# A change to a kernel

A Trainium2 kernel in raw Bass. Each change is traced through the code before it is run; then its result is given, and at the end why.

## The inputs

From the reference program:

~~~python
D_MODEL = 1024
BATCH = 1
SEQ = 128
DEPTH = 2
DEC_BATCH = 1
DEC_SEQ = 256
PAST_LEN = 128
GRID_W = 64
MLA_HEADS = 8
QK_NOPE_DIM = 64
QK_ROPE_DIM = 32
QK_HEAD_DIM = QK_NOPE_DIM + QK_ROPE_DIM
V_HEAD_DIM = 64
KV_LORA_RANK = 256
MLA_WIDTH = MLA_HEADS * V_HEAD_DIM
RET_HEADS = 4
RET_DK = 128
RET_DV = 128
RET_CHUNK = 128
RET_WIDTH = RET_HEADS * RET_DV
MIX_WIDTH = MLA_WIDTH + RET_WIDTH
IN_SIZES = (MLA_HEADS * QK_HEAD_DIM, KV_LORA_RANK, QK_ROPE_DIM,
            RET_HEADS * RET_DK, RET_HEADS * RET_DK, RET_HEADS * RET_DV, RET_WIDTH)
IN_COLS = sum(IN_SIZES)
D_FF = 2816
N_EXPERTS = 8
TOP_K = 2
EXPERT_FF = 1408
N_DENSE = (DEPTH + 1) // 2
N_MOE = DEPTH // 2
Q_BLOCK = 128
ROPE_BASE = 10000.0
EPS = 1e-6
kernel_name = "hybrid_mla_retention_diffusion_step"
~~~

The reference program's inputs, by name, type and shape:

~~~text
x_prompt: float32 [1, 128, 1024]
x_sample: float32 [1, 256, 1024]
cache_ckv: float32 [1, 2, 128, 256]
cache_krope: float32 [1, 2, 128, 32]
state_ret: float32 [1, 2, 2, 4, 128, 128]
c: float32 [1, 1024]
c_ctx: float32 [1024]
attn_norm: float32 [2, 1024]
ffn_norm: float32 [2, 1024]
w_ada: float32 [2, 1024, 6144]
b_ada: float32 [2, 6144]
w_in: float32 [2, 1024, 3104]
kv_norm: float32 [2, 256]
w_ukv: float32 [2, 256, 1024]
q_norm: float32 [2, 96]
k_norm: float32 [2, 96]
decay_logit: float32 [2, 2, 4]
w_out: float32 [2, 1024, 1024]
w_ffn_gate: float32 [1, 1024, 2816]
w_ffn_up: float32 [1, 1024, 2816]
w_ffn_down: float32 [1, 2816, 1024]
w_router: float32 [1, 1024, 8]
w_exp_gate: float32 [1, 8, 1024, 1408]
w_exp_up: float32 [1, 8, 1024, 1408]
w_exp_down: float32 [1, 8, 1408, 1024]
~~~

## The kernel

This version passes the check below. Parts that the changes do not touch are left out, as marked.

~~~python
import concourse.bass as bass
from concourse import mybir
from contextlib import ExitStack
P = 128
D = 1024
DK = D // P
NT = 3
TOK = NT * P
KIND = (0, 1, 1)
DEPTH = 2
HEADS, NOPE, ROPE = 8, 64, 32
HD = NOPE + ROPE
VD = 64
LORA = 256
RH, RD = 4, 128
Q, CKV, KRP, QR, KR, VR, GG = 0, 768, 1024, 1056, 1568, 2080, 2592
# ... lines 17 to 21 left out
RING = 3
BLK = 256
ADA_COLS = 2048
ADA_UNITS = 6 * D // ADA_COLS
# ... lines 26 to 49 left out
def hybrid_step(nc, x_prompt, x_sample, cache_ckv, cache_krope, state_ret, c, c_ctx, attn_norm, ffn_norm,
# ... lines 51 to 59 left out
    def add(kind, src, size, shape, free=None):
# ... lines 61 to 73 left out
    with sems:
# ... lines 75 to 80 left out
        IN, UKV, OUT = {}, {}, {}
# ... lines 82 to 85 left out
        for l in range(DEPTH):
# ... lines 87 to 100 left out
            if l == 0:
                DN, DM = len(chunks), n_split
# ... lines 103 to 116 left out
        bias_loaded, modrow_made, mod_stored, mod_loaded = sem("bias_loaded"), sem("modrow_made"), sem("mod_stored"), sem("mod_loaded")
# ... lines 118 to 126 left out
        sc_psum, sc_masked, st_psum, st_made, state_stored = (sem(n) for n in (
            "sc_psum", "sc_masked", "st_psum", "st_made", "state_stored"))
        ro_psum, ro_sq, ro_ss, ro_rstd, ro_made = (sem(n) for n in ("ro_psum", "ro_sq", "ro_ss", "ro_rstd", "ro_made"))
        ckvc_loaded, tail_made, tail_ss, tail_eps, v_made, sqk_made, ckvT_psum, ckvT_hi, ckvT_made = (sem(n) for n in (
# ... lines 131 to 134 left out
        s_psum, negmax, exp_made, pT_psum, pT_made, pv_psum, a_made = (sem(n) for n in (
            "s_psum", "negmax", "exp_made", "pT_psum", "pT_made", "pv_psum", "a_made"))
        mT_psum, mT_hi, mT_made, x1_made = sem("mT_psum"), sem("mT_hi"), sem("mT_made"), sem("x1_made")
        gate_silu, act_made, acth_made, actl_made, x2_made = (sem(n) for n in (
# ... lines 139 to 152 left out
        def sb(name, shape, dt=f32, where=None):
            return (where or mem).enter_context(nc.sbuf_tensor(name, shape, dt))
        with mem:
# ... lines 156 to 167 left out
            stat = sb("stat", [P, 64])
            pstat = sb("pstat", [P, 128])
# ... lines 170 to 180 left out
            ident = cst("ident")
# ... lines 182 to 193 left out
            for l in range(DEPTH):
                with ExitStack() as ph:
                    proj = sb(f"proj{l}", [P, NT, IN_COLS], f32, ph)
                    m = {"proj": proj, "sqk": nw[:].rearrange("p (b h e) -> p b h e", b=2, h=HEADS)}
                    with ExitStack() as a:
                        m["hTh"] = sb(f"hTh{l}", [P, DK, TOK], f32r, a)
                        m["hTl"] = sb(f"hTl{l}", [P, DK, TOK], f32r, a)
                        m["htok"] = sb(f"htok{l}", [P, NT, D], f32, a)
# ... lines 202 to 212 stand in the diff
                        m["v"] = sb(f"v{l}", [P, 4, HEADS, VD], f32, a)
                        m["qT"] = sb(f"qT{l}", [HD, HEADS, TOK], f32, a)
                        with ExitStack() as b:
                            m["cTh"] = sb(f"cTh{l}", [P, 2, 512], f32r, b)
                            m["cTl"] = sb(f"cTl{l}", [P, 2, 512], f32r, b)
# ... lines 218 to 225 left out
            ffn = {}
# ... lines 227 to 291 left out
            def expert_hi(act, s, r, k, static=False):
                expert_wait(act, r, k)
                if static:
                    act.wait_ge(*splits[MM + k - RING]["free"])
                elif k < RING:
                    act.wait_ge(ed_done, ED * r + k + 1)
                else:
                    act.wait_ge(*expert_free(r, k - RING))
                z = e_size(k)
                s.activation(whi[:, k % RING, 0:z], mraw(k % MRING)[:, 0:z], ACT.Copy).then_inc(hi_made, 1)
            def expert_lo(dve, v, r, k):
                dve.wait_ge(hi_made, MM + EK * r + k + 1)
                z = e_size(k)
                v.tensor_tensor(wlo[:, k % RING, 0:z], mraw(k % MRING)[:, 0:z], whi[:, k % RING, 0:z].bitcast(f32),
                                ALU.subtract).then_inc(lo_made, 1)
            def expert_free(r, k):
                if k < KD - 1:
                    return (eu_done, EG * r + k // 2 + 1) if k % 2 else (eg_done, EJ * r + k // 2 + 1)
                if k == KD - 1:
# ... lines 311 to 318 stand in the diff
                for b in range(2):
                    act.wait_ge(gath_psum, 2 * r + b + 1)
                    s.activation(moe["xtok"][:, 512 * b:512 * (b + 1)], psum[2 * b][:], ACT.Copy).then_inc(xtok_made, 1)
            def act_turn(act, s, r):
                for b in range(2):
                    act.wait_ge(xT_psum, 2 * r + b + 1)
                    s.activation(moe["xeh"][:, 4 * b:4 * b + 4, :],
                                 psum[1 + 2 * b][:].rearrange("p (c i) -> p c i", c=4), ACT.Copy).then_inc(xe_hi, 1)
            def make_act_expert(act, s):
                def eT(r, j):
                    act.wait_ge(eT_psum, EJ * r + j + 1)
                    w = min(2, EF - 2 * j)
                    s.activation(moe["eTh"][:, 2 * j:2 * j + w, :],
                                 psum[4 + j % 2][:, 0:P * w].rearrange("p (c i) -> p c i", c=w), ACT.Copy).then_inc(eT_hi, 1)
                def body(r, more):
                    s.activation(moe["warm"][:], half[:, 0:1], ACT.Silu)
                    for j in range(EJ):
# ... lines 336 to 344 left out
                        if j == EG - 1:
                            act.wait_ge(pickT_psum, r + 1)
                            s.activation(moe["pickT"][:], psum[3][:, 0:TOK].rearrange("p (t i) -> p t i", t=NT),
                                         ACT.Copy).then_inc(pickT_made, 1)
                            s.activation(moe["gw"][:], psum[3][:, TOK:TOK + 1], ACT.Copy).then_inc(pickT_made, 1)
# ... lines 350 to 386 left out
            def dve_moe(dve, v, link, barrier):
# ... lines 388 to 393 stand in the diff
                    last = v.max(R[:, 2, t, :], R[:, 0, t, :])
                link(last)
                for t in range(NT):
                    last = v.max_index(moe["ix"][:, t, :], R[:, 2, t, :], R[:, 0, t, :])
# ... lines 398 to 403 stand in the diff
                link(v.tensor_tensor(R[:, 5, :, 1:2], R[:, 5, :, 0:1], R[:, 1, :, 0:1], ALU.mult))
# ... lines 405 to 409 left out
                                               ALU.is_equal, ALU.mult)
# ... lines 411 to 416 stand in the diff
                for cc in range(1 + CHUNKS_OVER):
# ... lines 418 to 425 left out
                barrier()
# ... lines 427 to 435 left out
                def gather(r):
                    for b in range(2):
                        dve.wait_ge(xe_hi, 2 * r + b + 1)
                        v.tensor_tensor(moe["xel"][:, 4 * b:4 * b + 4, :], psum[1 + 2 * b][:].rearrange("p (c i) -> p c i", c=4),
                                        moe["xeh"][:, 4 * b:4 * b + 4, :].bitcast(f32), ALU.subtract).then_inc(xe_made, 1)
                def eT(r, j):
                    dve.wait_ge(eT_hi, EJ * r + j + 1)
                    w = min(2, EF - 2 * j)
                    v.tensor_tensor(moe["eTl"][:, 2 * j:2 * j + w, :], psum[4 + j % 2][:, 0:P * w].rearrange("p (c i) -> p c i", c=w),
                                    moe["eTh"][:, 2 * j:2 * j + w, :].bitcast(f32), ALU.subtract).then_inc(eT_made, 1)
# ... lines 446 to 729 left out
            def _(pool):
# ... lines 731 to 737 left out
                def barrier():
                    phase[0] += 1
                    g.drain().then_inc(pool_phase, 1)
                    for s in (pe_phase, act_phase, dve_phase):
                        pool.wait_ge(s, phase[0])
# ... lines 743 to 747 left out
                def load_bias(u):
                    l, k = divmod(u, ADA_UNITS)
                    src = b_ada[l, ADA_COLS * k:ADA_COLS * (k + 1)].rearrange("(j c) -> j c", j=4)
# ... lines 751 to 777 left out
                def rstd(dst, src, scale, ready, val, out):
                    pool.wait_ge(ready, val)
                    link(g.tensor_scalar(src, src, scale, EPS, ALU.mult, ALU.add))
                    w = src.shape[-1]
                    g.tensor_tensor(dst, src, half[:, 0:w], ALU.pow).then_inc(out, 1)
# ... lines 783 to 805 left out
                for l in range(DEPTH):
# ... lines 807 to 827 left out
                    for kt in range(4):
                        src = kpe[:] if kt == 1 else proj[:, (0, 1, 1, 2)[kt], KRP:KRP + ROPE]
# ... lines 830 to 834 left out
                    g.tensor_scalar(pstat[:, 28:32], stat[:, 56:60], 1.0 / HD, EPS, ALU.mult, ALU.add).then_inc(tail_eps, 1)
# ... lines 836 to 843 left out
                    for part, pos in ((QR, 7), (KR, 9)):
                        pool.wait_ge(proj_made, NB * NT * l + NT * pos)
# ... lines 846 to 881 stand in the diff
                    g.dma_start(dst, x[:, t, :]).then_inc(y_stored, 16)
                pool.wait_ge(y_stored, 16 * NT)
                pool.wait_ge(cache_stored, 32 * DEPTH)
                pool.wait_ge(state_stored, 32 * DEPTH)
            @block.scalar
            def _(act):
# ... lines 888 to 890 left out
                def barrier():
                    phase[0] += 1
                    s.drain().then_inc(act_phase, 1)
                    for q in (pe_phase, pool_phase, dve_phase):
                        act.wait_ge(q, phase[0])
                def split_to(m):
                    while nxt[0] <= m and nxt[0] < len(splits):
                        q = splits[nxt[0]]
                        raw_wait(act, q["n"])
                        if pre_free(q["m"]):
                            act.wait_ge(*pre_free(q["m"]))
                        z = q["size"]
                        s.activation(whi[:, q["m"] % RING, 0:z], raw[:, q["n"] % RING, 0:z], ACT.Copy).then_inc(hi_made, 1)
                        nxt[0] += 1
# ... lines 905 to 916 left out
                def norm(n, m):
                    for t in range(NT):
                        if n == 3:
                            act.wait_ge(htok_made, NT * n + t + 1)
                            s.activation(moe["hth"][:, t, :], m["htok"][:, t, :], ACT.Copy).then_inc(hth_made, 1)
                        act.wait_ge(hT_psum, NT * n + t + 1)
                        for b in range(2):
                            s.activation(m["hTh"][:, 4 * b:4 * b + 4, P * t:P * (t + 1)],
                                         psum[2 * t + b][:].rearrange("p (c i) -> p c i", c=4), ACT.Copy)\
                                .then_inc(hT_hi_made, 1)
# ... lines 927 to 933 left out
                for l in range(DEPTH):
# ... lines 935 to 937 left out
                    for p in range(NB):
# ... lines 939 to 944 left out
                        if p == 1:
                            act.wait_ge(proj_made, NB * NT * l + NT * 2)
                            for t in range(NT):
                                if t:
                                    act.wait_ge(ckv_ss, NT * l + t)
                                s.activation(m["sq"][:, 0:LORA], proj[:, t, CKV:CKV + LORA], ACT.Square,
                                             accum_out=stat[:, 8 + t:9 + t]).then_inc(ckv_ss, 1)
# ... lines 952 to 956 left out
                        if p == 2:
                            act.wait_ge(ckvc_loaded, 32 * (l + 1))
                            for kt in range(4):
                                src = kpe[:] if kt == 1 else proj[:, (0, 1, 1, 2)[kt], KRP:KRP + ROPE]
# ... lines 961 to 971 left out
                    barrier()
                    for t in range(NT):
                        act.wait_ge(rT_psum, 2 * NT * l + 2 * t + 1)
                        s.activation(m["qrT"][:, t], psum[2 * t][:].rearrange("p (h i) -> p h i", h=RH), ACT.Copy).then_inc(rT_made, 1)
                    for t in range(NT):
                        s.activation(proj[:, t, GG:GG + 512], proj[:, t, GG:GG + 512], ACT.Silu).then_inc(silu_g, 1)
# ... lines 978 to 992 stand in the diff
                        for hb in range(2):
                            act.wait_ge(ukv_psum, 8 * l + 2 * kt + hb + 1)
                            src = psum[UKV_BANK[kt] + hb][:].rearrange("p (h e) -> p h e", h=4)
                            s.activation(m["sqk"][:, kt % 2, 4 * hb:4 * hb + 4, :], src[:, :, 0:NOPE], ACT.Square).then_inc(sqk_made, 1)
                            s.activation(m["v"][:, kt, 4 * hb:4 * hb + 4, :], src[:, :, NOPE:NOPE + VD], ACT.Copy).then_inc(v_made, 1)
# ... lines 998 to 1003 left out
                    for u in range(24):
# ... lines 1005 to 1008 left out
# ... lines 1009 to 1015 stand in the diff
                            s.activation(m["mTh"][:, 4 * b:4 * b + 4, P * t:P * (t + 1)],
                                         psum[2 * t + b][:].rearrange("p (c i) -> p c i", c=4), ACT.Copy).then_inc(mT_hi, 1)
                    split_to(OUT[l, 3]["m"] + (2 if l == 0 else 0))
# ... lines 1019 to 1028 stand in the diff
                            n0, m0 = DN + off, DM + off
                            raw_wait(act, n0, it)
                            act.wait_ge(*dense_free(off, it))
                            s.activation(whi[:, m0 % RING, :], raw[:, n0 % RING, :], ACT.Copy).then_inc(hi_made, 1)
                        def dense_evac(i, par):
                            for ft in range(2):
                                act.wait_ge(gate_done, 2 * i + ft + 1)
                                s.activation(ffn["sg"][:, ft, :], psum[6][:, 0:TOK], ACT.Silu).then_inc(gate_silu, 1)
                                act.wait_ge(act_made, 2 * i + ft + 1)
                                s.activation(ffn["acth"][:, par, ft, :], ffn["act"][:, ft, :], ACT.Copy).then_inc(acth_made, 1)
                        dense_evac(0, 0)
                        with act.Fori(0, (DENSE - 1) // 2) as b:
                            for h in range(2):
# ... lines 1042 to 1044 left out
                                dense_evac(2 * b + (h + 1), (h + 1) % 2)
# ... lines 1046 to 1057 stand in the diff
                        act_expert = make_act_expert(act, s)
# ... lines 1059 to 1065 left out
            def _(dve):
# ... lines 1067 to 1074 left out
                def barrier():
                    phase[0] += 1
                    v.drain().then_inc(dve_phase, 1)
                    for q in (pe_phase, pool_phase, act_phase):
                        dve.wait_ge(q, phase[0])
                def split_to(m):
                    while nxt[0] <= m and nxt[0] < len(splits):
                        q = splits[nxt[0]]
                        dve.wait_ge(hi_made, q["m"] + 1)
                        z = q["size"]
                        v.tensor_tensor(wlo[:, q["m"] % RING, 0:z], raw[:, q["n"] % RING, 0:z],
                                        whi[:, q["m"] % RING, 0:z].bitcast(f32), ALU.subtract).then_inc(lo_made, 1)
                        nxt[0] += 1
# ... lines 1088 to 1094 left out
                def make_modrow(u):
                    dve.wait_ge(ada_used, DK * (u + 1))
                    dve.wait_ge(bias_loaded, 64 * (u + 1))
                    if u > 1:
                        dve.wait_ge(mod_stored, 16 * (u - 1))
                    elif u == 1:
                        dve.wait_ge(spread_psum, 8)
                    v.tensor_tensor(modrow[:], psum[6 + u % 2][:], brow[:], ALU.add).then_inc(modrow_made, 1)
# ... lines 1103 to 1108 left out
                def norm(n, m, between=None):
                    def scale(t):
                        h = m["htok"][:, t, :]
                        dve.wait_ge(rstd_made, NT * n + t + 1)
                        if n == 0:
                            dve.wait_ge(shift_made, 4 if t else 2)
                        link(v.scalar_tensor_tensor(out=h, in0=x[:, t, :], scalar=pstat[:, t:t + 1],
                                                    in1=modsb[:, KIND[t], 1, :], op0=ALU.mult, op1=ALU.mult))
                        v.tensor_tensor(h, h, modsb[:, KIND[t], 0, :], ALU.add).then_inc(htok_made, 1)
                    def low(t):
                        if n == 3:
                            dve.wait_ge(hth_made, t + 1)
                            v.tensor_tensor(moe["htl"][:, t, :], m["htok"][:, t, :], moe["hth"][:, t, :].bitcast(f32),
                                            ALU.subtract).then_inc(htl_made, 1)
                        for b in range(2):
                            dve.wait_ge(hT_hi_made, 2 * NT * n + 2 * t + b + 1)
                            c = slice(4 * b, 4 * b + 4)
                            v.tensor_tensor(m["hTl"][:, c, P * t:P * (t + 1)],
                                            psum[2 * t + b][:].rearrange("p (c i) -> p c i", c=4),
                                            m["hTh"][:, c, P * t:P * (t + 1)].bitcast(f32), ALU.subtract).then_inc(hT_made, 1)
                    scale(0)
                    scale(1)
                    low(0)
                    scale(2)
                    if between:
                        between()
                    low(1)
                    low(2)
# ... lines 1137 to 1145 left out
                dve.wait_ge(const_loaded, 16)
# ... lines 1147 to 1153 stand in the diff
                    def rows(name):
                        return cst(name).rearrange("p (d i) -> p d i", d=2).unsqueeze(2).to_broadcast([P, 2, RH, P])
                    v.tensor_scalar(dec[:, 1, :], lgl, float(P), None, ALU.mult)
                    v.tensor_tensor(dec[:, 0, :].rearrange("p (d h) -> p d h", d=2), lgl.rearrange("p (d h) -> p d h", d=2),
                                    cst("kexp").unsqueeze(2).to_broadcast([P, 2, RH]), ALU.mult)
# ... lines 1159 to 1163 left out
                    for p in range(NB):
# ... lines 1165 to 1188 left out
                        if 8 <= p < 8 + NT:
                            t = p - 8
                            src = proj[:, t, Q:Q + HEADS * HD].rearrange("p (h d) -> p h d", h=HEADS)
                            dve.wait_ge(qk_rstd, 7 * l + t + 1)
                            link(v.tensor_tensor(src, src, pstat[:, 32 + 8 * t:40 + 8 * t].unsqueeze(2).to_broadcast([P, HEADS, HD]), ALU.mult))
                            v.tensor_tensor(src, src, wrow[:, LORA:LORA + HD].unsqueeze(1).to_broadcast([P, HEADS, HD]),
                                            ALU.mult).then_inc(qk_made, 1)
# ... lines 1196 to 1202 stand in the diff
                        v.tensor_tensor(m["kd"][:, i], kr, dec[:, 0, RH * d:RH * (d + 1)].unsqueeze(2).to_broadcast([P, RH, RD]),
                                        ALU.mult).then_inc(kd_made, 1)
                    for t in range(NT):
                        dve.wait_ge(rT_psum, 2 * NT * l + 2 * t + 2)
                        v.tensor_scalar(m["krT"][:, t], psum[2 * t + 1][:].rearrange("p (h i) -> p h i", h=RH), RD ** -0.5, None,
# ... lines 1208 to 1211 left out
                                v.tensor_tensor(m["qd"][:, 2 * (t - 1) + d], m["qrT"][:, t], qdec[:, d], ALU.mult).then_inc(qd_made, 1)
# ... lines 1213 to 1218 stand in the diff
                        up = psum[3 + i % 3][:].rearrange("p (h e) -> p h e", h=RH)
                        if i < 2:
                            v.tensor_copy(m["st"][:, i], up).then_inc(st_made, 1)
                        else:
                            d = i - 2
                            link(v.tensor_tensor(S1[:, d], S0[:, d], dec[:, 1, RH * d:RH * (d + 1)].unsqueeze(2).to_broadcast([P, RH, RD]), ALU.mult))
                            v.tensor_tensor(S1[:, d], S1[:, d], up, ALU.add).then_inc(st_made, 1)
# ... lines 1226 to 1231 stand in the diff
                        link(v.tensor_tensor(dst, psum[t][:].rearrange("p (h e) -> p h e", h=RH),
                                             pstat[:, 16 + 4 * t:20 + 4 * t].unsqueeze(2).to_broadcast([P, RH, RD]), ALU.mult))
# ... lines 1234 to 1240 stand in the diff
                    def key_scale(kt):
                        dve.wait_ge(qk_rstd, 7 * l + NT + kt + 1)
                        r = pstat[:, 56 + 8 * kt:64 + 8 * kt]
                        for hb in range(2):
                            v.tensor_tensor(m["kcat"][kt][:, 4 * hb:4 * hb + 4, 0:NOPE],
                                            psum[UKV_BANK[kt] + hb][:].rearrange("p (h e) -> p h e", h=4)[:, :, 0:NOPE],
# ... lines 1247 to 1249 left out
                    def head_evac(i):
# ... lines 1251 to 1260 stand in the diff
                            head_evac(kt)
# ... lines 1262 to 1269 left out
                    def row_max(u):
                        nk = P if u < HEADS else 3 * P
                        dve.wait_ge(s_psum, 24 * l + u + 1)
                        v.tensor_reduce(stat[:, 32 + u:33 + u], psum[SCORE_BANK[u % 3]][:, 0:nk], axis=AX.X, op=ALU.max, negate=True)\
                            .then_inc(negmax, 1)
                    def divide(t):
# ... lines 1276 to 1279 left out
                        v.tensor_tensor(proj[:, t, Q:Q + 512].rearrange("p (h e) -> p h e", h=HEADS),
                                        psum[4 + t % 2][:].rearrange("p (h e) -> p h e", h=HEADS),
                                        pstat[:, o:o + 8].unsqueeze(2).to_broadcast([P, HEADS, VD]), ALU.mult).then_inc(a_made, 1)
# ... lines 1283 to 1294 left out
                    divide(NT - 1)
# ... lines 1296 to 1302 stand in the diff
                            c = slice(4 * b, 4 * b + 4)
                            v.tensor_tensor(m["mTl"][:, c, P * t:P * (t + 1)], psum[2 * t + b][:].rearrange("p (c i) -> p c i", c=4),
                                            m["mTh"][:, c, P * t:P * (t + 1)].bitcast(f32), ALU.subtract).then_inc(mT_made, 1)
                    make_scale(2 * l + 1)
                    dve.wait_ge(gate_loaded, 32 * (2 * l + 1))
                    for j in range(4):
                        split_to(OUT[l, j]["m"] + 2 if l == 0 else min(OUT[l, j]["m"] + 2, MM - 1))
                        for t in range(NT):
# ... lines 1311 to 1313 left out
                            if n >= 2:
# ... lines 1315 to 1327 stand in the diff
                            dve.wait_ge(hi_made, m0 + 1 + 3 * it)
                            v.tensor_tensor(wlo[:, m0 % RING, :], raw[:, n0 % RING, :], whi[:, m0 % RING, :].bitcast(f32),
                                            ALU.subtract).then_inc(lo_made, 1)
                        def dense_evac(i, par):
                            for ft in range(2):
                                dve.wait_ge(gate_silu, 2 * i + ft + 1)
                                dve.wait_ge(up_done, 2 * i + ft + 1)
                                v.tensor_tensor(ffn["act"][:, ft, :], psum[7][:, 0:TOK], ffn["sg"][:, ft, :], ALU.mult).then_inc(act_made, 1)
                                dve.wait_ge(acth_made, 2 * i + ft + 1)
                                v.tensor_tensor(ffn["actl"][:, par, ft, :], ffn["act"][:, ft, :],
                                                ffn["acth"][:, par, ft, :].bitcast(f32), ALU.subtract).then_inc(actl_made, 1)
# ... lines 1339 to 1346 left out
                        nxt[0] = DM + 3 * DENSE
# ... lines 1348 to 1354 stand in the diff
                                dve.wait_ge(down_done, DENSE + 1)
                                cs = slice(512 * hf, 512 * (hf + 1))
# ... lines 1357 to 1364 stand in the diff
            def _(pe):
# ... lines 1366 to 1368 left out
                def barrier():
                    phase[0] += 1
                    nc.tensor.drain().then_inc(pe_phase, 1)
                    for q in (act_phase, pool_phase, dve_phase):
                        pe.wait_ge(q, phase[0])
# ... lines 1374 to 1377 left out
                def ada_chunk():
# ... lines 1379 to 1382 left out
                    if k == 0 and u >= 2:
                        pe.wait_ge(modrow_made, u - 1)
# ... lines 1385 to 1389 left out
                def norm(n, m):
                    for t in range(NT):
                        pe.wait_ge(htok_made, NT * n + t + 1)
                        for c_ in range(DK):
                            last = nc.tensor.transpose(psum[2 * t + c_ // 4][:, P * (c_ % 4):P * (c_ % 4 + 1)],
                                                       m["htok"][:, t, P * c_:P * (c_ + 1)], ident)
                        last.then_inc(hT_psum, 1)
# ... lines 1397 to 1407 left out
                for l in range(DEPTH):
# ... lines 1409 to 1443 left out
                    for i, t in enumerate((0, 0, 1, 2)):
                        pe.wait_ge(kd_made, 4 * l + i + 1)
                        if i == 3:
                            pe.wait_ge(st_made, 4 * l + 1)
# ... lines 1448 to 1452 left out
                    for t in range(NT):
                        pe.wait_ge(sc_masked, NT * l + t + 1)
                        if t == 1:
                            pe.wait_ge(st_made, 4 * (l + 1))
                        for h in range(RH):
                            o = psum[t][:, P * h:P * (h + 1)]
                            last = mm(o, m["at"][:, t, h, :], proj[:, t, VR + RD * h:VR + RD * (h + 1)], start=True, stop=(t == 0))
                            if t:
                                sf, sb_ = (S0, S1) if t == 1 else (S1, S0)
# ... lines 1462 to 1475 stand in the diff
                    wh = whi[:, q["m"] % RING, :].rearrange("p (k n) -> p k n", n=1024)
# ... lines 1477 to 1483 stand in the diff
                            if i not in (0, 4, 6):
                                pe.wait_ge((headT_lo, headT_hi)[hb], 7 * l + (4 if i == 5 else i))
                            for h in range(4):
                                hh = 4 * hb + h
                                src = m["kcat"][i - NT][:, hh, :] if i >= NT else proj[:, i, Q + HD * hh:Q + HD * (hh + 1)]
                                last = nc.tensor.transpose(psum[HEAD_BANK[i] + hb][0:HD, P * h:P * (h + 1)], src, ident)
                            last.then_inc(hT2_psum, 1)
# ... lines 1491 to 1496 stand in the diff
                        for hb in range(2):
                            for k in range(2):
                                cs = slice(512 * hb, 512 * (hb + 1))
                                last = mm3(psum[UKV_BANK[kt] + hb][:], m["cTh"][:, k, ts], m["cTl"][:, k, ts],
# ... lines 1501 to 1509 left out
                    def scores(u):
                        t, h = divmod(u, HEADS)
                        k0, nk = (0, P) if t == 0 else (P, 3 * P)
                        mm(psum[SCORE_BANK[u % 3]][:, 0:nk], m["qT"][:, h, P * t:P * (t + 1)], kT[:, h, k0:k0 + nk], start=True, stop=True)\
                            .then_inc(s_psum, 1)
                    def values(u):
# ... lines 1516 to 1518 left out
                        if h == 0 and t == 2:
                            pe.wait_ge(a_made, 3 * l + 1)
# ... lines 1521 to 1527 left out
                    for u in range(24):
                        n = 1 if u < HEADS else 3
                        pe.wait_ge(exp_made, 24 * l + u + 1)
                        for i in range(n):
                            last = nc.tensor.transpose(psum[2 + u % 2][:, P * i:P * (i + 1)], proj[:, u % 3, KR + P * i:KR + P * (i + 1)], ident)
# ... lines 1533 to 1536 left out
                            ada_chunk()
# ... lines 1538 to 1545 stand in the diff
                        last.then_inc(mT_psum, 1)
                    for j in range(4):
# ... lines 1548 to 1551 left out
                        for t in range(NT):
                            if j == 0:
                                pe.wait_ge(mT_made, 2 * NT * l + 2 * (t + 1))
                            if j >= 2:
                                pe.wait_ge(x1_made, 12 * l + 3 * (j - 2) + t + 1)
                            ts = slice(P * t, P * (t + 1))
                            for k in range(DK):
# ... lines 1559 to 1569 stand in the diff
        "b_ada", "w_in", "kv_norm", "w_ukv", "q_norm", "k_norm", "decay_logit", "w_out", "w_ffn_gate", "w_ffn_up",
# ... lines 1571 to 1629 left out
~~~

## The check

Each version is built for the chip and then run in the instruction-level simulator with its race detector on. The run must end, and the outputs must be finite and agree with the reference within bounds. A version can fail by a data race, a semaphore race, a deadlock, NaN or inf, wrong values, a read of memory that it has not written, or a refusal by the build. The simulator fills memory that was never written with NaN and refuses most reads of bytes that still belong to an earlier tile. The race detector takes semaphore waits and drains, with what follows from them, as order. Queue order serves between TensorE's matmuls and transposes, except in the row-tile case below; on another engine it does not order a compute instruction's write after an earlier compute instruction's read, whatever the distance. It also counts as data races, when nothing orders them, two engines on one PSUM bank and 32-partition quadrant, reads included; two matmuls from different row tiles of one tiling mode into one bank and quadrant; and two Pool instructions in which different Q7 cores both read or both write the same 16 partitions, the cores being counted from each operand's start partition. A wait on an engine's compute instruction covers its earlier compute instructions. Most reads of SBUF or PSUM bytes last written under another tensor's name are refused, padding included.

## Change 1, to the kernel above

~~~diff
--- before.py
+++ after.py
@@ -202,11 +202,11 @@
                         m["rt"] = m["htok"][:, 1, :].rearrange("p (b n) -> p b n", b=2)
                         m["sq"] = m["htok"][:, 2, 0:HEADS * HD]
                     with ExitStack() as a:
+                        m["at"] = sb(f"at{l}", [P, NT, RH, P], f32, a)
                         m["qrT"] = sb(f"qrT{l}", [P, NT, RH, P], f32, a)
                         m["krT"] = sb(f"krT{l}", [P, NT, RH, P], f32, a)
                         m["kd"] = sb(f"kd{l}", [P, 4, RH, P], f32, a)
                         m["qd"] = sb(f"qd{l}", [P, 4, RH, P], f32, a)
-                        m["at"] = sb(f"at{l}", [P, NT, RH, P], f32, a)
                         m["st"] = sb(f"st{l}", [P, 2, RH, P], f32, a)
                     with ExitStack() as a:
                         m["k3"] = sb(f"keys3{l}", [P, HEADS, HD], f32, a)
@@ -311,8 +311,9 @@
                     return (eg_done, EJ * (r + 1))
                 return (ed_done, ED * r + (k - KD) + 1 + RING)
             SPREAD_BANK = (0, 1, 2, 3, 4, 5, 7, 6)
-            HEAD_BANK = (0, 0, 0, 0, 4, 0, 2)
-            UKV_BANK = (2, 4, 6, 2)
+            HEAD_BANK = (0, 0, 0, 0, 2, 0, 4)
+            UKV_BANK = (4, 2, 6, 4)
+            CKV_BANK = (6, 7)
             SCORE_BANK = (0, 1, 6)
             SCATTER_AT = ((0,), (1,), (2,), (3,), (4, 5), ())
             def act_gather(act, s, r):
@@ -388,6 +389,7 @@
                 R = moe["r"]
                 dve.wait_ge(wr_hi, 1)
                 v.tensor_tensor(moe["wrl"][:], moe["wr"][:], moe["wrh"][:].bitcast(f32), ALU.subtract).then_inc(wr_made, 1)
+                expert_lo(dve, v, 0, 0)
                 dve.wait_ge(lg_psum, 1)
                 link(v.tensor_copy(R[:, 0], psum[0][:, 0:NT * 8].rearrange("p (t e) -> p t e", t=NT)))
                 for t in range(NT):
@@ -398,6 +400,7 @@
                 link(last)
                 v.tensor_copy(R[:, 3], moe["ix"][:])
                 v.tensor_tensor(R[:, 1, :, 0:1], R[:, 2, :, 1:2], R[:, 2, :, 0:1], ALU.subtract).then_inc(route_made, 1)
+                expert_lo(dve, v, 0, 1)
                 dve.wait_ge(lg_exp, 1)
                 link(v.tensor_scalar(R[:, 4, :, 0:1], R[:, 1, :, 0:1], 1.0, None, ALU.add))
                 link(v.reciprocal(R[:, 5, :, 0:1], R[:, 4, :, 0:1]))
@@ -411,6 +414,7 @@
                 link(last)
                 v.tensor_tensor(moe["cmb"][:], R[:, 8], R[:, 9], ALU.add)
                 v.tensor_tensor(R[:, 10], R[:, 6], R[:, 7], ALU.add).then_inc(route_made, 1)
+                expert_lo(dve, v, 0, 2)
                 dve.wait_ge(rank_psum, 1)
                 link(v.tensor_scalar(R[:, 11], psum[1][:, 0:NT * 8].rearrange("p (t e) -> p t e", t=NT), 1.0, None, ALU.add))
                 link(v.tensor_tensor(R[:, 11], R[:, 11], R[:, 10], ALU.mult))
@@ -846,36 +850,37 @@
                         for t in (1, 2):
                             v = proj[:, t, part:part + RH * RD].rearrange("p (h d) -> p h d", h=RH)
                             rope(v, "cosr", "sinr", t, RH, RD, m["rt"], link)
+                    barrier()
                     store_mod(ADA_UNITS * l + 1)
+                    for t in range(NT):
+                        rstd(pstat[:, 16 + 4 * t:20 + 4 * t], stat[:, 16 + 4 * t:20 + 4 * t], 1.0 / RD, ro_ss,
+                             NT * l + t + 1, ro_rstd)
+                    pool.wait_ge(st_made, 4 * l + 2)
+                    for d in range(2):
+                        g.dma_start(new_state[0, l, d].rearrange("h d e -> d h e"), m["st"][:, d]).then_inc(state_stored, 16)
                     load_gate(l, 0)
                     store_mod(ADA_UNITS * l + 2)
-                    barrier()
-                    for t in range(NT):
-                        rstd(pstat[:, 16 + 4 * t:20 + 4 * t], stat[:, 16 + 4 * t:20 + 4 * t], 1.0 / RD, ro_ss,
-                             NT * l + t + 1, ro_rstd)
-                    barrier()
-                    for d in range(2):
-                        g.dma_start(new_state[0, l, d].rearrange("h d e -> d h e"), m["st"][:, d]).then_inc(state_stored, 16)
                     for kt in range(4):
                         o = 56 + 8 * kt
                         pool.wait_ge(qk_ss, 7 * l + 3 + kt + 1)
                         link(g.tensor_scalar(pstat[:, o:o + 8], pstat[:, o:o + 8], 1.0 / HD, pstat[:, 28 + kt:29 + kt], ALU.mult, ALU.add))
                         g.tensor_tensor(pstat[:, o:o + 8], pstat[:, o:o + 8], half[:], ALU.pow).then_inc(qk_rstd, 1)
                     pool.wait_ge(state_stored, 32 * (l + 1))
-                    barrier()
+                    pool.wait_ge(s_psum, 24 * (l + 1))
                     load_sb(2 * l + 1)
                     if l == 0:
                         store_mod(ADA_UNITS)
                     norm_rstd(2 * l + 1)
-                    barrier()
                     load_gate(l, 1)
                     if l == 1:
+                        pool.wait_ge(x1_made, 24)
                         g.dma_start(moe["wr"][:], w_router[0].rearrange("(k p) n -> p k n", p=P)).then_inc(wr_loaded, 16)
                     if l == 0:
                         pool.wait_ge(htok_made, NT * 2)
                         load_sb(2)
                         norm_rstd(2)
-                    barrier()
+                    else:
+                        barrier()
                 for t in range(NT):
                     pool.wait_ge(x2_made, NT + t + 1)
                     dst = y_prompt[0] if t == 0 else y_sample[0, P * (t - 1):P * t, :]
@@ -978,15 +983,15 @@
                     for t in range(NT):
                         act.wait_ge(ro_psum, NT * l + t + 1)
                         s.activation(m["at"][:, t].rearrange("p h i -> p (h i)"), psum[t][:], ACT.Square).then_inc(ro_sq, 1)
-                    barrier()
                     for b in range(2):
                         act.wait_ge(ckvT_psum, 2 * l + b + 1)
                         s.activation(m["cTh"][:, :, 256 * b:256 * (b + 1)],
-                                     psum[b][:].rearrange("p (k i) -> p k i", k=2), ACT.Copy).then_inc(ckvT_hi, 1)
+                                     psum[CKV_BANK[b]][:].rearrange("p (k i) -> p k i", k=2), ACT.Copy).then_inc(ckvT_hi, 1)
                     def head_evac(i):
                         act.wait_ge(hT2_psum, 14 * l + 2 * i + 1)
                         dst = m["qT"][:, 0:4, P * i:P * (i + 1)] if i < NT else kT[:, 0:4, P * (i - NT):P * (i - NT + 1)]
                         s.activation(dst, psum[HEAD_BANK[i]][0:HD, :].rearrange("p (h i) -> p h i", h=4), ACT.Copy).then_inc(headT_lo, 1)
+                    act.wait_ge(ro_ss, NT * (l + 1))
                     for kt in range(4):
                         if kt >= 2:
                             act.wait_ge(qk_ss, 7 * l + 3 + kt - 1)
@@ -1009,7 +1014,6 @@
                         s.activation(proj[:, u % 3, KR:KR + nk], psum[SCORE_BANK[u % 3]][:, 0:nk], ACT.Exp,
                                      bias=stat[:, 32 + u:33 + u], accum_out=pstat[:, 96 + u:97 + u]).then_inc(exp_made, 1)
                     split_to(OUT[l, 0]["m"] + 1)
-                    barrier()
                     for t in range(NT):
                         act.wait_ge(mT_psum, NT * l + t + 1)
                         for b in range(2):
@@ -1019,10 +1023,6 @@
                     squares(2 * l + 1, (ffn, moe)[l], lambda t: (x1_made, 12 * l + 9 + t + 1))
                     if l == 0:
                         split_to(DM + 2)
-                    if l == 1:
-                        for k in range(RING):
-                            expert_hi(act, s, 0, k, static=True)
-                    barrier()
                     norm(2 * l + 1, (ffn, moe)[l])
                     if l == 0:
                         def dense_split(off, it):
@@ -1046,12 +1046,14 @@
                                 dense_split(5, i)
                         nxt[0] = DM + 3 * DENSE
                         split_to(IN[1, 0]["m"] + 1)
+                        act.wait_ge(state_stored, 32)
                         squares(2, mix[1], lambda t: (x2_made, t + 1))
                         split_to(IN[1, 0]["m"] + 2)
-                        barrier()
                     else:
                         act.wait_ge(wr_loaded, 16)
                         s.activation(moe["wrh"][:], moe["wr"][:], ACT.Copy).then_inc(wr_hi, 1)
+                        for k in range(RING):
+                            expert_hi(act, s, 0, k, static=True)
                         act.wait_ge(route_made, 1)
                         s.activation(moe["r"][:, 1, :, 0:1], moe["r"][:, 1, :, 0:1], ACT.Exp).then_inc(lg_exp, 1)
                         barrier()
@@ -1147,7 +1149,7 @@
                 for l in range(DEPTH):
                     m = mix[l]
                     proj = m["proj"]
-                    norm(2 * l, m, lambda: split_to(IN[l, 0]["m"] + 1))
+                    norm(2 * l, m, lambda: split_to(IN[l, 0]["m"] + (1, 2)[l]))
                     dve.wait_ge(htok_made, NT * (2 * l + 1))
                     lgl = lg[:, l, :]
                     lgb = lgl.rearrange("p (d h) -> p d h", d=2).unsqueeze(3).to_broadcast([P, 2, RH, P])
@@ -1196,7 +1198,6 @@
                         if p == 7:
                             make_modrow(ADA_UNITS * l + 1)
                     split_to(UKV[l]["m"])
-                    make_modrow(ADA_UNITS * l + 2)
                     barrier()
                     for i, (t, d) in enumerate(((0, 0), (0, 1), (1, 0), (2, 1))):
                         kr = proj[:, t, KR:KR + RH * RD].rearrange("p (h e) -> p h e", h=RH)
@@ -1213,6 +1214,7 @@
                     for t in range(NT):
                         dve.wait_ge(sc_psum, NT * l + t + 1)
                         v.tensor_tensor(m["at"][:, t], psum[t][:].rearrange("p (h i) -> p h i", h=RH), maskT, ALU.mult).then_inc(sc_masked, 1)
+                    make_modrow(ADA_UNITS * l + 2)
                     dve.wait_ge(s0_loaded, 16 * (l + 1))
                     for i in range(4):
                         dve.wait_ge(st_psum, 4 * l + i + 1)
@@ -1226,6 +1228,10 @@
                     for t in range(NT):
                         dve.wait_ge(ro_sq, NT * l + t + 1)
                         v.tensor_reduce(stat[:, 16 + 4 * t:20 + 4 * t], m["at"][:, t], axis=AX.X, op=ALU.add).then_inc(ro_ss, 1)
+                    for b in range(2):
+                        dve.wait_ge(ckvT_hi, 2 * l + b + 1)
+                        v.tensor_tensor(m["cTl"][:, :, 256 * b:256 * (b + 1)], psum[CKV_BANK[b]][:].rearrange("p (k i) -> p k i", k=2),
+                                        m["cTh"][:, :, 256 * b:256 * (b + 1)].bitcast(f32), ALU.subtract).then_inc(ckvT_made, 1)
                     for t in range(NT):
                         dve.wait_ge(ro_rstd, NT * l + t + 1)
                         dst = proj[:, t, QR:QR + RH * RD].rearrange("p (h e) -> p h e", h=RH)
@@ -1234,7 +1240,6 @@
                         dve.wait_ge(silu_g, NT * l + t + 1)
                         v.tensor_tensor(proj[:, t, QR:QR + 512], proj[:, t, QR:QR + 512], proj[:, t, GG:GG + 512],
                                         ALU.mult).then_inc(ro_made, 1)
-                    barrier()
                     def key_ss(kt):
                         dve.wait_ge(sqk_made, 8 * l + 2 * kt + 2)
                         v.tensor_reduce(pstat[:, 56 + 8 * kt:64 + 8 * kt], m["sqk"][:, kt % 2], axis=AX.X, op=ALU.add).then_inc(qk_ss, 1)
@@ -1251,10 +1256,6 @@
                         dve.wait_ge(hT2_psum, 14 * l + 2 * i + 2)
                         dst = m["qT"][:, 4:8, P * i:P * (i + 1)] if i < NT else kT[:, 4:8, P * (i - NT):P * (i - NT + 1)]
                         v.tensor_copy(dst, psum[HEAD_BANK[i] + 1][0:HD, :].rearrange("p (h i) -> p h i", h=4)).then_inc(headT_hi, 1)
-                    for b in range(2):
-                        dve.wait_ge(ckvT_hi, 2 * l + b + 1)
-                        v.tensor_tensor(m["cTl"][:, :, 256 * b:256 * (b + 1)], psum[b][:].rearrange("p (k i) -> p k i", k=2),
-                                        m["cTh"][:, :, 256 * b:256 * (b + 1)].bitcast(f32), ALU.subtract).then_inc(ckvT_made, 1)
                     for kt in range(4):
                         key_ss(kt)
                         if kt < NT:
@@ -1296,7 +1297,6 @@
                     if l == 0:
                         make_modrow(ADA_UNITS)
                     split_to(OUT[l, 0]["m"] + 1)
-                    barrier()
                     for t in range(NT):
                         for b in range(2):
                             dve.wait_ge(mT_hi, 2 * NT * l + 2 * t + b + 1)
@@ -1315,13 +1315,7 @@
                                 dve.wait_ge(x1_made, 12 * l + n - 1)
                             link(v.tensor_tensor(m["tmp"][:, n % 2, :], psum[3 * (j % 2) + t][:, 0:BLK], modg[:, KIND[t], cs], ALU.mult))
                             v.tensor_tensor(x[:, t, cs], x[:, t, cs], m["tmp"][:, n % 2, :], ALU.add).then_inc(x1_made, 1)
-                    if l == 0:
-                        split_to(DM + 2)
-                    else:
-                        for k in range(RING):
-                            expert_lo(dve, v, 0, k)
-                    barrier()
-                    norm(2 * l + 1, (ffn, moe)[l])
+                    norm(2 * l + 1, (ffn, moe)[l], lambda: split_to(DM + 2) if l == 0 else None)
                     if l == 0:
                         def dense_split(off, it):
                             n0, m0 = DN + off, DM + off
@@ -1348,7 +1342,7 @@
                         make_scale(2)
                         split_to(IN[1, 0]["m"] + 1)
                         dve.wait_ge(gate_loaded, 64)
-                        for t in range(NT):
+                        def residual(t):
                             if t:
                                 dve.wait_ge(x2_made, t)
                             for hf in range(2):
@@ -1357,8 +1351,9 @@
                                 link(v.tensor_tensor(ffn["tmp"][:, hf, :], psum[2 * t + hf][:], modg[:, KIND[t], cs], ALU.mult))
                                 last = v.tensor_tensor(x[:, t, cs], x[:, t, cs], ffn["tmp"][:, hf, :], ALU.add)
                             last.then_inc(x2_made, 1)
-                        split_to(IN[1, 0]["m"] + 2)
-                        barrier()
+                        for t in range(NT):
+                            residual(t)
+                        dve.wait_ge(x2_made, NT)
                     else:
                         dve_moe(dve, v, link, barrier)
             @block.tensor
@@ -1462,14 +1457,14 @@
                                 mm(o, m["qd"][:, 2 * (t - 1), h, :], sf[:, 0, h, :], start=False, stop=False)
                                 last = mm(o, m["qd"][:, 2 * (t - 1) + 1, h, :], sb_[:, 1, h, :], start=False, stop=True)
                         last.then_inc(ro_psum, 1)
-                    barrier()
                     pe.wait_ge(ckvc_loaded, 32 * (l + 1))
+                    pe.wait_ge(modrow_made, ADA_UNITS * (l + 1))
                     for b in range(2):
                         for i in range(2):
                             kt = 2 * b + i
                             src = cc[:] if kt == 1 else proj[:, (0, 1, 1, 2)[kt], CKV:CKV + LORA]
                             for k in range(2):
-                                last = nc.tensor.transpose(psum[b][:, 256 * k + P * i:256 * k + P * (i + 1)], src[:, P * k:P * (k + 1)], ident)
+                                last = nc.tensor.transpose(psum[CKV_BANK[b]][:, 256 * k + P * i:256 * k + P * (i + 1)], src[:, P * k:P * (k + 1)], ident)
                         last.then_inc(ckvT_psum, 1)
                     q = UKV[l]
                     pe.wait_ge(lo_made, q["m"] + 1)
@@ -1477,7 +1472,7 @@
                     wl = wlo[:, q["m"] % RING, :].rearrange("p (k n) -> p k n", n=1024)
                     def heads(i):
                         if i < NT:
-                            pe.wait_ge(ckvT_made, 2 * l + 2)
+                            pe.wait_ge(ro_made, NT * (l + 1))
                         else:
                             pe.wait_ge(qk_made, 7 * l + i + 1)
                         for hb in range(2):
@@ -1491,6 +1486,8 @@
                     for kt in range(4):
                         pe.wait_ge(ckvT_made, 2 * l + kt // 2 + 1)
                         ts = slice(P * kt, P * (kt + 1))
+                        if kt == 0:
+                            pe.wait_ge(st_made, 4 * (l + 1))
                         if kt == 3:
                             pe.wait_ge(qk_made, 7 * l + NT + 1)
                             pe.wait_ge(v_made, 8 * l + 2)
@@ -1538,8 +1535,8 @@
                         if u:
                             values(u - 1)
                     values(23)
-                    barrier()
-                    for t in range(NT):
+                    for t in range(NT):
+                        pe.wait_ge(a_made, 3 * l + t + 1)
                         for c_ in range(DK):
                             o = Q + P * c_ if c_ < 4 else QR + P * (c_ - 4)
                             last = nc.tensor.transpose(psum[2 * t + c_ // 4][:, P * (c_ % 4):P * (c_ % 4 + 1)], proj[:, t, o:o + P], ident)
@@ -1559,11 +1556,9 @@
                                 last = mm3(psum[3 * (j % 2) + t][:, 0:BLK], m["mTh"][:, k, ts], m["mTl"][:, k, ts],
                                            wh[:, k, :], wl[:, k, :], k == 0, k == DK - 1)
                             last.then_inc(out_psum, 1)
-                    barrier()
                     norm(2 * l + 1, (ffn, moe)[l])
                     if l == 0:
                         pe_dense(pe, mm)
-                        barrier()
                     else:
                         pe_moe(pe, mm, mm3, barrier)
 _INS = ["x_prompt", "x_sample", "cache_ckv", "cache_krope", "state_ret", "c", "c_ctx", "attn_norm", "ffn_norm", "w_ada",
~~~

### Trace

1. The hunks in order.
- Scratch: `at` moves to the front of its group.
- Banks: `HEAD_BANK` becomes (0,0,0,0,2,0,4), `UKV_BANK` (4,2,6,4), `CKV_BANK` (6,7).
- `dve_moe`: three `expert_lo` calls are inserted.
- Pool: the first barrier moves ahead of `store_mod(3l+1)`; the state DMA waits `st_made`; `load_gate` and `store_mod(3l+2)` come later; new waits are `s_psum` 24(l+1) and `x1_made` 24; the final barrier is only for l=1.
- ACT: four barriers go, three per layer plus l=0's last; waits on `ro_ss` and `state_stored` are added; `expert_hi` moves after `wrh`.
- DVE: the same barriers go; `make_modrow(3l+2)` moves after the masks; the `cTl` writes move before the retention scaling; splits move into `norm`; a wait `x2_made` NT is added.
- PE: the same barriers go; waits on `modrow_made`, `ro_made`, `st_made` and `a_made` are added.

2. Do barrier counts still agree? In the printed code the old count per layer was 5 on Pool (two at and after `ro_rstd`, one before `load_sb`, one after `norm_rstd`, one at the end). ACT also had 5: before `rT_psum`, after `ro_sq`, before `mT_psum`, before `norm`, and at the end. Now each has the first one, plus one for l=1. DVE keeps the one after `split_to(UKV[l]["m"])` and the one in `dve_moe`. PE keeps an unseen first one and passes `barrier` to `pe_moe`. The counts match if the left-out first part is unchanged, as the diff says.

3. Does moving `make_modrow` make a cycle? For u=2 it waits `mod_stored` 16*(2-1)=16, the store of unit 1. Pool issues that just after the barrier, and `modrow_made` 2 came at p==7. Unit 0 goes through `spread_psum`, which explains the constant 16(u-1). DVE reaches `make_modrow(2)` after `sc_psum`, which needs neither. PE then waits `modrow_made` 3 before the ckv transposes. No cycle. The `load_bias` call sites are left out, but the old `store_mod(2)` waited on that row, so bias 2 had to be loaded by an earlier Pool line, and those lines keep their order before `store_mod(2)`. For l=1 the values are u=5, `mod_stored` 64, `modrow_made` 6.

4. Are banks 6 and 7 free for ckvT? Units 0..3l+2 are in 6+u%2, all read once `modrow_made` is 3(l+1). Between barrier and ckvT the printed banks are 0..5. The ACT and DVE reads of 6 and 7 precede `ckvT_made` 2l+2, which PE waits at kt=2 before UKV writes 6 and 7. Closed.

5. Other UKV banks. kt=0 writes 4 and 5, used by `st_psum` (3+i%3); `st_made` 4(l+1) is waited. kt=1 writes 2 and 3, and bank 2 holds the t=2 retention output, which DVE reads until `ro_made` 3(l+1). `heads(0)` waits that; its call inside the loop is in left-out lines, but DVE's `if kt < NT` followed by `head_evac(kt)` has the same shape. kt=3 reuses 4 and 5 after `qk_made` 7l+4 and `v_made` 8l+2, the two readers of kt=0. `heads(4)` now uses 2, where `UKV_BANK[1]` is 2, and `heads(6)` uses 4, where `UKV_BANK[3]` is 4: old pairs with 2 and 4 exchanged.

6. Do pT (banks 2,3) and values (banks 4,5) now meet an unread head bank? `heads(6)` in 4,5 is evacuated by ACT and DVE before their first `exp_made` and `negmax`. PE waits `exp_made` before the pT transposes and values, and exp follows `negmax`. Both evacuations are covered.

7. SBUF offsets in the scratch, bytes per partition. `at` 0–6144, `qrT` –12288, `krT` –18432, `kd` –26624, `qd` –34816, `st` –38912. Next group: `k3` 0–3072, `v` –11264, `qT` –23552, `cTh` –27648, `cTl` –31744.
`cTh` and `cTl` cover `kd` and `qd`, read by PE. ACT waits `ckvT_psum`, later on PE than those matmuls, and a wait covers earlier instructions. `cTl` follows `ckvT_hi`.
`v` covers `at` and `qrT`: ACT waits `ro_ss` 3(l+1), after DVE's reductions, and `ukv_psum` for PE.
`k3` covers `at`, read by DVE itself: `key_scale` waits `qk_rstd`, which follows `qk_ss` from a later DVE instruction, so the wait comes round through Pool.
`qT` covers `qrT`, `krT` and `kd`; `hT2_psum` orders both writers. DVE's own `qrT` reads end with `qd_made`, needed by PE.

8. Can `st` be overwritten while its DMA reads it? The printed tensors end at 31744, below 34816. `mTh`, `mTl` and `tmp` are placed in left-out lines. At the scratch base they would end at 26624; nested after `qT` they would reach `st`, and no printed wait puts `mTh` behind `state_stored`. This cannot be settled from the printed text. For l=1, `sq` lies in `htok[:,2]`, 32768–35840, overlapping `st`; `act.wait_ge(state_stored, 32)` closes it.

9. Pool loads. `load_sb(2l+1)` fills `nw`, aliased by `sqk`; the last `key_ss` is before any `negmax`, so `s_psum` 24(l+1) covers it. `load_gate(l, 1)` overwrites `modg`: is DVE still reading it? `norm_rstd` needs the squares of t=2, which wait `x1_made` 12l+12, the last user. Closed.

10. mT phase. t=0 writes banks 0,1, last read by exp and row max, covered by `exp_made` through u=23. t=1 uses 2,3, covered by the values' need of pT. t=2 uses 4,5: pv of t=2 in 4 and t=1 in 5, covered by `a_made` 3l+3. Then the output j=0 writes bank t after `mT_made` 6l+2(t+1); banks 3..5 are written at j=1, after all six.

11. Second norm without barrier. DVE has waited `out_psum` for every tile, so PE no longer reads `mTh`. PE's `norm` waits `htok_made`, later than DVE's bank 3..5 reads. `scale(0)` waits only for `x1_made` 12l+10 through `rstd_made`, so the last `tmp` read on DVE may be open. It would matter only if the new `htok[0]` overlaps `tmp`; that layout is left out. At the l=0 end, `dve.wait_ge(x2_made, NT)` closes the same question.

12. Splits and experts. DVE's `split_to(DM + 2)` inside `norm` waits `hi_made`; ACT does its matching split before `norm`. The l=1 norm's IN+2 split was made by ACT after `squares(2)`. In the MoE, ACT does `wrh`, three `expert_hi`, then waits `route_made` 1; DVE's `expert_lo(0,0)` needs only the first. Each hi waits a PE `free` from the output stage, already ahead in program. No cycle.

13. The state DMA waits `st_made` 4l+2, exactly the two `st` copies. Layer 1 loads into shared buffers follow Pool's `htok_made` 6, which covers PE and DVE of layer 0 attention.

14. Weighing: no printed line gives a certain fault. The riskiest new access is `cTh` and `v` over the retention scratch, closed by `ckvT_psum` and `ro_ss`. What remains open is the hidden placement of `mTh` against `st`, and of `htok[0]` against `tmp`. The forecast is a pass.

Verdict before the run: it passes the check (chance of passing: 75 in 100).

### Result

The version passed the check.

## Why change 1 passed

A near version deadlocked:

~~~text
DeadlockException: Deadlock detected!
simulate(): machine quiescent with 40 timeline(s) still parked — deadlock:
  core 0 I-1222: parked on SemWait { wait: SyncWait { sync_type: semaphore, id: 203, ant_name: Some("dve_phase"), wait_mode: sem_ge_imm, wait_value: Some(1), wait_reg: None }, receive_overhead_ns: 4 }
  core 0 I-139: parked on SemWait { wait: SyncWait { sync_type: semaphore, id: 106, ant_name: Some("ada_used"), wait_mode: sem_ge_imm, wait_value: Some(25), wait_reg: None }, receive_overhead_ns: 0 }
[cut]
~~~

From that version to this one:

~~~diff
--- before.py
+++ after.py
@@ -1199,5 +1199,4 @@
                             make_modrow(ADA_UNITS * l + 1)
                     split_to(UKV[l]["m"])
-                    make_modrow(ADA_UNITS * l + 2)
                     barrier()
                     for i, (t, d) in enumerate(((0, 0), (0, 1), (1, 0), (2, 1))):
@@ -1216,4 +1215,5 @@
                         dve.wait_ge(sc_psum, NT * l + t + 1)
                         v.tensor_tensor(m["at"][:, t], psum[t][:].rearrange("p (h i) -> p h i", h=RH), maskT, ALU.mult).then_inc(sc_masked, 1)
+                    make_modrow(ADA_UNITS * l + 2)
                     dve.wait_ge(s0_loaded, 16 * (l + 1))
                     for i in range(4):
@@ -1459,4 +1459,5 @@
                         last.then_inc(ro_psum, 1)
                     pe.wait_ge(ckvc_loaded, 32 * (l + 1))
+                    pe.wait_ge(modrow_made, ADA_UNITS * (l + 1))
                     for b in range(2):
                         for i in range(2):
~~~

The easiest place to break was the store of mod unit 1. This change puts Pool's `barrier()` ahead of `store_mod(ADA_UNITS * l + 1)`. `make_modrow` waits `mod_stored` at `16 * (u - 1)`, so unit 2 needs 16, the store of unit 1. In the near version DVE calls `make_modrow(ADA_UNITS * l + 2)` before its own `barrier()`. DVE waits first for `bias_loaded` at 64 * 3 and would then wait for the store; Pool issues both the bias load and the store only past its barrier, and that barrier waits for DVE's drain. The message's park on `dve_phase` at 1 fits this circle at l = 0. The `ada_used` park at 25 is likely a bystander: it waits for one use more than unit 2 itself needs, 8 * 3 = 24.

Here the call stands after the `sc_masked` loop, so DVE reaches the barrier first and Pool can store. The move takes DVE's read of bank 6 (6 + 2 % 2; bank 7 for unit 5 at l = 1) out of the barrier's cover, and `CKV_BANK = (6, 7)` lets the ckv transposes write that bank. `pe.wait_ge(modrow_made, ADA_UNITS * (l + 1))` states the order, at 3 and then 6. The printed code already gives it: PE waits `st_made` at `4 * (l + 1)` in the retention loop before the ckv transposes, and DVE increments `st_made` only after `make_modrow(ADA_UNITS * l + 2)`. Dropping only the `modrow_made` wait is not run; by that chain it should leave no race on bank 6 or 7. The deciding rule, that a wait must not need an increment held behind a barrier that itself waits for the waiter and that the waiter has not joined, comes from the code.

The trace in hindsight. The forecast was right. Step 3 decided it: it placed unit 1's store after Pool's barrier and found `mod_stored` at 16 reachable; step 4 closed banks 6 and 7. Step 14 ranked `cTh` and `v` over the retention scratch as riskiest, while the near version broke at step 3's place. Steps 3 and 5 leaned on left-out lines for the `load_bias` and `heads` call sites. Steps 8 and 11 left `mTh` against `st` and `htok[0]` against `tmp` open; the run settles both for the checker, not for the chip.

To carry over. When a store moves behind an all-engine barrier, check every wait on its semaphore that an engine meets before joining that barrier. When such a call then moves past the barrier, check that some wait, new or already there, covers each PSUM bank it reads.
